# Two-layer trunk with RWKV time mixing, a gating unit and feed-forward blocks

A Trainium2 kernel in Tile, and a series of changes to it. Each change is traced through the code, then its result is given.

The kernel keeps 512 tokens of width 1024 in four row tiles and passes them through an RWKV block, a gating unit and feed-forward blocks. Most projections split each operand into a high and a low part, and `mm3` adds three matmuls into one PSUM bank. In `rwkv`, the string `PLAN` sets the order in which the four head groups go through projection, `early`, `front`, `v_proj`, `back`, `scan` and `finish`, with some intermediates staged through DRAM tiles. SBUF tiles share a fixed number of slots per tag, for example seven for `e2` and two for `f0`, and each PSUM bank is a tag with one buffer. Data dependences between tiles and the release of slots order the engines; no semaphore is written by hand.

## The inputs

The reference program's inputs, by name, type and shape:

~~~text
x: float32 [1, 512, 1024]
norm_gains: float32 [2, 4, 1024]
rwkv_mix: float32 [1, 6, 1024]
rwkv_w_rkv: float32 [1, 3, 1024, 1024]
rwkv_w0: float32 [1, 1024]
rwkv_w1: float32 [1, 1024, 64]
rwkv_w2: float32 [1, 64, 1024]
rwkv_a0: float32 [1, 1024]
rwkv_a1: float32 [1, 1024, 64]
rwkv_a2: float32 [1, 64, 1024]
rwkv_g1: float32 [1, 1024, 160]
rwkv_g2: float32 [1, 160, 1024]
rwkv_k_k: float32 [1, 1024]
rwkv_k_a: float32 [1, 1024]
rwkv_r_k: float32 [1, 16, 64]
rwkv_gn_w: float32 [1, 1024]
rwkv_gn_b: float32 [1, 1024]
rwkv_w_o: float32 [1, 1024, 1024]
sgu_w_in: float32 [1, 1024, 2048]
sgu_b_in: float32 [1, 2048]
sgu_ln_w: float32 [1, 1024]
sgu_ln_b: float32 [1, 1024]
sgu_ws: float32 [1, 8, 128, 128]
sgu_bs: float32 [1, 8, 128]
sgu_w_out: float32 [1, 1024, 1024]
ffn_w_gate: float32 [2, 1024, 2816]
ffn_w_up: float32 [2, 1024, 2816]
ffn_w_down: float32 [2, 2816, 1024]
~~~

## The kernel

This version passes the check below. Parts that the changes do not touch are left out, as marked.

~~~python
from contextlib import ExitStack
import concourse.bass as bass
import concourse.tile as tile
from concourse import mybir
from concourse.masks import make_identity
F32 = mybir.dt.float32
F32R = mybir.dt.float32r
I32 = mybir.dt.int32
AF = mybir.ActivationFunctionType
ALU = mybir.AluOpType
P = 128
T = 512
D = 1024
KT = D // P
TT = T // P
H2 = 8
C = 64
NC = T // C
DFF = 2816
NJ = DFF // P
RMS_EPS = 1e-6
GN_EPS = 64e-5
LN_EPS = 1e-5
LN_HALF = -0.6931471805599453
BANKS_RWKV = dict(pa=(0,), pl=(1, 2), pt=(3, 4), pb=(5, 6), pe=(0, 7, 3, 4), us=(0,), yp=(7,), mp=(5,), pf=(6,),
                  h0=(0, 1, 2, 3), h1=(4, 7, 5, 6), tr=(1, 2))
BANKS = dict(pa=(3, 0, 4, 7), pb=(1, 2, 5, 6), h0=(1, 2, 5, 6), h1=(3, 0, 4, 7), tr=(1, 2, 5, 6))
SLOTS = 17
E2 = 7
PLAN = "P0 P1 E0 P2 E1 P3 E2 E3 X0 F0 V0 V1 F1 B0 V2 V3 S0 F2 B1 N0 S1 F3 B2 N1 S2 B3 N2 S3 N3".split()
XSLOTS = 13
DECAY = 0.5 * 0.6065306597126334
class Trunk:
    def __init__(self, ctx, tc, ins, out):
        self.ctx, self.tc, self.nc = ctx, tc, tc.nc
        self.i = ins
        self.out = out
        nc = tc.nc
        ep = ctx.enter_context
        self.const = ep(tc.tile_pool(name="const", bufs=1))
        self.wp = ep(tc.tile_pool(name="wp", bufs=2))
        self.xp = ep(tc.tile_pool(name="xp", bufs=TT))
        self.f0p = ep(tc.tile_pool(name="f0p", bufs=2))
        self.gp = ep(tc.tile_pool(name="gp", bufs=2))
        self.sm = ep(tc.tile_pool(name="sm", bufs=4))
        self.sp = ep(tc.tile_pool(name="sp", bufs=1))
        self.wx, self.nw = None, 0
        self.side = nc.vector
        self.ps = ep(tc.tile_pool(name="ps", bufs=1, space=bass.MemoryType.PSUM))
        self.tags, self.turn = BANKS_RWKV, {}
        self.ident = self.const.tile([P, P], F32, name="ident")
        make_identity(nc, self.ident)
    def bank(self, tag, name):
        use = self.tags[tag]
        n = self.turn.get(use, 0)
        self.turn[use] = n + 1
        return self.ps.tile([P, 512], F32, name=name, tag=f"b{use[n % len(use)]}", bufs=1)
    def pa(self, name="pa"):
        return self.bank("pa", name)
    def pb(self, name="pb"):
        return self.bank("pb", name)
    def accs(self, half):
        return [self.bank("h1" if half else "h0", "acc") for _ in range(TT)]
    def slot(self, shape, dt, name, tag="s"):
        if tag == "x":
            return self.sx.tile(shape, dt, name=name, tag="x", bufs=XSLOTS)
        return self.sp.tile(shape, dt, name=name, tag="s", bufs=SLOTS)
    def split(self, hi, lo, src):
        self.nc.scalar.copy(hi, src)
        self.nc.vector.tensor_tensor(lo, src, hi.bitcast(F32), op=ALU.subtract)
    def weight(self, src, pool=False):
        nc = self.nc
        shape = [P] + list(src.shape[1:])
        raw = self.wp.tile(shape, F32, name="wraw", tag="wraw", bufs=2)
        nc.sync.dma_start(out=raw, in_=src)
        self.nw += 1
        wp = self.wx if self.wx and self.nw % 2 else self.wp
        hi = wp.tile(shape, F32R, name="whi", tag="whi", bufs=2)
        lo = wp.tile(shape, F32R, name="wlo", tag="wlo", bufs=2)
        if pool:
            nc.scalar.copy(hi, raw)
            nc.gpsimd.tensor_tensor(lo, raw, hi.bitcast(F32), op=ALU.subtract)
        else:
            self.split(hi, lo, raw)
        return hi, lo
    def mm3(self, out, lhs, rhs, start, stop):
        mm = self.nc.tensor.matmul
        mm(out, lhs[0], rhs[0], start=start, stop=False)
        mm(out, lhs[0], rhs[1], start=False, stop=False)
        mm(out, lhs[1], rhs[0], start=False, stop=stop)
    def rsqrt(self, ss, n, scale, eps):
        nc, sm = self.nc, self.sm
        v = nc.vector
        a = sm.tile([P, n], F32, name="nr_a", tag="nr_a")
        v.tensor_scalar(a, ss, scale, eps, op0=ALU.mult, op1=ALU.add)
        h = sm.tile([P, n], I32, name="nr_h", tag="nr_h")
        v.tensor_scalar(h, a.bitcast(I32), 1, None, op0=ALU.arith_shift_right)
        y = sm.tile([P, n], F32, name="nr_y", tag="nr_y")
        v.tensor_scalar(y.bitcast(I32), h, -1.0, float(0x5F3759DF), op0=ALU.mult, op1=ALU.add)
        t = sm.tile([P, n], F32, name="nr_t", tag="nr_t")
# ... lines 101 to 105 left out
    def bcast_row(self, row):
        t = self.gp.tile([P, D], F32, name="gain", tag="gain", bufs=2)
        self.nc.gpsimd.dma_start(out=t, in_=row.partition_broadcast(P))
        return t
    def small(self, name):
        return self.sm.tile([P, 1], F32, name=name, tag=name, bufs=6 if name in ("rc", "rh") else 4)
    def sumsq(self, src, junk):
        s = self.small("ss")
        self.nc.scalar.activation(junk, src, AF.Square, accum_out=s)
        return s
    def part(self, s, scale, eps):
        g = self.side
        c, h = self.small("rc"), self.small("rh")
        g.tensor_scalar(c, s, scale, eps, op0=ALU.mult, op1=ALU.add)
        g.tensor_scalar(h, s, -0.5 * scale, -0.5 * eps, op0=ALU.mult, op1=ALU.add)
        return c, h
    def rsqrt1(self, s, part, scale):
        nc, v = self.nc, self.nc.vector
        c, h = part
        r, m, y, t = (self.small(n) for n in ("rr", "rm", "ry", "rt"))
        nc.scalar.activation(r, s, AF.Sqrt, scale=scale, bias=c[:, 0:1])
        self.side.tensor_scalar(m, s, -0.5 * scale, h[:, 0:1], op0=ALU.mult, op1=ALU.add)
        v.reciprocal(r, r)
        v.scalar_tensor_tensor(t, r, m[:, 0:1], r, op0=ALU.mult, op1=ALU.mult)
        v.scalar_tensor_tensor(y, t, 1.5, r, op0=ALU.add, op1=ALU.mult)
        return y
    def rows_T(self, xt, sums, bank):
        nc = self.nc
        y = self.rsqrt1(sums[1], self.part(sums[0], 1.0 / D, RMS_EPS), 1.0 / D)
        dg = self.sm.tile([P, P], F32, name="dg", tag="dg", bufs=2)
        nc.vector.tensor_scalar(dg, self.ident, y[:, 0:1], None, op0=ALU.mult)
        for q in range(2):
            pt = bank("ptr")
            for j in range(4):
                kt = q * 4 + j
                nc.tensor.matmul(pt[:, j * P:(j + 1) * P], xt[:, kt * P:(kt + 1) * P], dg, start=True, stop=True)
            for j in range(4):
                yield q * 4 + j, pt[:, j * P:(j + 1) * P]
    def prenorm(self, col):
        hT = []
        def step(tt, xt, sums):
            if not hT:
                hT.extend(self.slot([P, 2, T], F32R, "hT") for _ in range(KT))
            tok = slice(tt * P, (tt + 1) * P)
            for kt, src in self.rows_T(xt, sums, lambda n: self.bank("tr", n)):
                g = self.vec[col][:, kt:kt + 1]
                hi, lo = hT[kt][:, 0, tok], hT[kt][:, 1, tok]
                self.nc.scalar.activation(hi, src, AF.Copy, scale=g)
                self.nc.vector.scalar_tensor_tensor(lo, src, g, hi.bitcast(F32), op0=ALU.mult, op1=ALU.subtract)
        return hT, step
    def start_x(self, xts, step):
        for tt in range(TT):
            junk = self.sm.tile([P, D], F32, name="hn", tag="hn", bufs=2)
            step(tt, xts[tt], [self.sumsq(xts[tt][:, c:c + 512], junk[:, c:c + 512]) for c in (0, 512)])
    def out_proj(self, acts, wrows, nk, row, xts, store=None, tail=6, step=None):
# ... lines 161 to 165 left out
        for half in range(2):
            cols = slice(half * 512, half * 512 + 512)
            acc = self.accs(half)
            def mms(k, tt, w):
                tok = slice(tt * P, (tt + 1) * P)
                hi, lo = acts(k)
                self.mm3(acc[tt], (hi[:, tok], lo[:, tok]), w, k == 0, k == nk - 1)
            def unit(u):
                hi, lo = self.weight(wrows(u)[:, :, cols])
                return [(hi[:, j, :], lo[:, j, :]) for j in range(2)]
# ... lines 176 to 186 left out
            for tt in range(TT):
                hn = self.sm.tile([P, D], F32, name="hn", tag="hn", bufs=2)
                lo, hi = hn[:, 0:512], hn[:, 512:1024]
                s = self.sumsq(acc[tt], lo)
                if half == 0:
                    if tt % 2 == 0:
                        ft = self.f0p.tile([P, 2, 512], F32, name="f0", tag="f0", bufs=2)
# ... lines 194 to 211 left out
    def ffn(self, li, xts, hT, store=None, step=None):
# ... lines 213 to 218 left out
        for j in range(NJ):
# ... lines 220 to 224 left out
            for a, b in halves:
                for w, acc in zip(ws, pp):
                    for kt in range(KT):
                        self.mm3(acc[:, a:b], (w[0][:, kt, :], w[1][:, kt, :]),
                                 (hT[kt][:, 0, a:b], hT[kt][:, 1, a:b]), kt == 0, kt == KT - 1)
            sg = self.fp.tile([P, T], F32, name="sg", tag="sg", bufs=1)
            nc.scalar.activation(sg, pp[0], AF.Silu)
            nc.vector.tensor_tensor(sg, sg, pp[1], op=ALU.mult)
            act = self.slot([P, 2, T], F32R, "act", "x" if j < XSLOTS else "s")
            self.split(act[:, 0, :], act[:, 1, :], sg)
            acts.append(act)
        self.out_proj(lambda k: (acts[k][:, 0, :], acts[k][:, 1, :]), lambda u: wd[u], NJ, gains[li, 3], xts, store, tail=6, step=step)
    def load_features(self):
        nc, i = self.nc, self.i
        names = [("mix", i["rwkv_mix"][0].rearrange("c (k p) -> (c k) p", p=P), 48)]
        for n in ("rwkv_w0", "rwkv_a0", "rwkv_k_k", "rwkv_k_a"):
            names.append((n, i[n][0].rearrange("(k p) -> k p", p=P), KT))
        names.append(("rwkv_r_k", i["rwkv_r_k"][0].rearrange("(k h) n -> k (h n)", h=2), KT))
        names.append(("b_in", i["sgu_b_in"][0, 0:D].rearrange("(k p) -> k p", p=P), KT))
        for li in range(2):
            for n in (0, 2):
                names.append((f"g{li}{n}", i["norm_gains"][li, n].rearrange("(k p) -> k p", p=P), KT))
        rows = self.sm.tile([P, D], F32, name="frows", tag="hn", bufs=2)[:, 0:P]
        self.vec, at = {}, 0
        vecT = self.const.tile([P, P], F32, name="vecT")
        for n, src, cnt in names:
            nc.sync.dma_start(out=rows[at:at + cnt, :], in_=src)
            self.vec[n] = vecT[:, at:at + cnt]
            at += cnt
        pt = self.pa("vt")
        nc.tensor.transpose(pt[:, 0:P], rows, self.ident)
        nc.vector.tensor_copy(vecT, pt[:, 0:P])
    def rwkv(self, nxt):
        nc, i, tc = self.nc, self.i, self.tc
        v, a, g = nc.vector, nc.scalar, nc.gpsimd
        mm = nc.tensor.matmul
        with ExitStack() as ctx:
            ep = ctx.enter_context
            rp = ep(tc.tile_pool(name="rp", bufs=1))
            dp = ep(tc.tile_pool(name="dp", bufs=1, space=bass.MemoryType.DRAM))
            Vd = dp.tile([T, D], F32, name="Vd")
            sa = [dp.tile([2, P, 2, T], F32, name="sa") for _ in range(4)]
            sb = [dp.tile([P, 2, NC, 2, C], F32, name="sb") for _ in range(4)]
            od = dp.tile([KT, P, T], F32, name="od")
            def e(name, shape=(P, T), dt=F32):
                return rp.tile(list(shape), dt, name=name, tag="e", bufs=2)
            def el(name, shape=(P, T), dt=F32):
                return rp.tile(list(shape), dt, name=name, tag="el", bufs=2)
            def e2(name, shape=(P, 2, T), dt=F32):
                return rp.tile(list(shape), dt, name=name, tag="e2", bufs=E2)
            def s4(name, shape, dt=F32):
                return self.slot(shape, dt, name)
            def xslot(name, shape, dt=F32):
                return self.xp.tile(shape, dt, name=name, tag="x", bufs=TT)
            def gslot(name, shape):
                return self.gp.tile(shape, F32, name=name, tag="gain", bufs=2)
            mk2 = rp.tile([P, 2, C], F32, name="mk2")
            g.memset(mk2, 1.0)
            for r in (0, 64):
                for j, op in ((0, ALU.is_gt), (1, ALU.is_ge)):
                    g.affine_select(out=mk2[r:r + 64, j, :], in_=mk2[r:r + 64, j, :], compare_op=op,
                                    fill=0.0, base=0, pattern=[[1, C]], channel_multiplier=-1)
            rmask = rp.tile([P, NC, C], mybir.dt.bfloat16, name="rmask")
            g.memset(rmask, 1.0)
            g.memset(rmask[:, :, 0:1], 0.0)
            bones = rp.tile([P, P], F32, name="bones")
            g.memset(bones, 0.0)
            g.memset(bones[0:64, 0:64], 1.0)
            g.memset(bones[64:128, 64:128], 1.0)
            halfb = rp.tile([P, 2, KT], F32, name="halfb")
            v.tensor_scalar(halfb[:, 0, :], self.vec["rwkv_w0"], 0.5, None, op0=ALU.mult)
            v.tensor_scalar(halfb[:, 1, :], self.vec["rwkv_a0"], -0.5, None, op0=ALU.mult)
            hka = rp.tile([P, 2, KT], F32, name="hka")
            v.tensor_scalar(hka[:, 0, :], self.vec["rwkv_k_a"], -1.0, None, op0=ALU.mult)
            v.tensor_scalar(hka[:, 1, :], self.vec["rwkv_k_a"], -1.0, 2.0, op0=ALU.mult, op1=ALU.add)
            nkk = rp.tile([P, KT], F32, name="nkk")
            v.tensor_scalar(nkk, self.vec["rwkv_k_k"], -1.0, None, op0=ALU.mult)
            lnh = rp.tile([P, 1], F32, name="lnh")
            g.memset(lnh, LN_HALF)
            hsel = rp.tile([P, 2], F32, name="hsel")
# ... lines 305 to 308 left out
            id32 = rp.tile([P, 32], F32, name="id32")
            g.memset(id32, 0.0)
            for r in range(0, P, 32):
                a.copy(id32[r:r + 32], self.ident[r:r + 32, r:r + 32])
            bdT = rp.tile([P, 16, 2, C], F32, name="bdT")
            g.memset(bdT, 0.0)
            x0 = [self.xp.tile([P, D], F32, name="x", tag="x", bufs=TT) for _ in range(TT)]
            for t in range(TT):
                nc.sync.dma_start(out=x0[t], in_=i["x"][0, t * P:(t + 1) * P, :])
            w1 = s4("w1", [P, KT, 2, 64])
# ... lines 319 to 321 left out
            for t in h:
                g.memset(t[:, :, 0:1], 0.0)
            def to_h(tt, xt, sums):
                for kt, src in self.rows_T(xt, sums, lambda n: self.bank("pl", n)):
                    dst = h[kt // 2][:, kt % 2, 1 + tt * P:1 + (tt + 1) * P]
                    gn = self.vec["g00"][:, kt:kt + 1]
                    if kt % 2:
                        a.activation(dst, src, AF.Copy, scale=gn)
                    else:
                        v.tensor_scalar(dst, src, gn, None, op0=ALU.mult)
# ... lines 332 to 335 left out
            omix = rp.tile([P, 48], F32, name="omix")
# ... lines 337 to 339 left out
            def mixed(c, kt):
                t = e("xs")
                a.activation(t, hk(kt), AF.Copy, scale=omixv(c, kt))
                v.scalar_tensor_tensor(t, hs(kt), mixv(c, kt), t, op0=ALU.mult, op1=ALU.add)
                return t
            def mixed_split(c, nx):
                r = []
                for kt in range(KT):
                    t = mixed(c, kt)
                    if kt < nx:
                        s = xslot("xsx", [P, 2, T], F32R)
                    else:
                        s = s4("xsp", [P, 2, T], F32R)
                    self.split(s[:, 0, :], s[:, 1, :], t)
                    r.append(s)
                return r
# ... lines 356 to 371 left out
            hid = rp.tile([P, 2, T], F32R, name="hid")
            self.split(hid[:, 0, :], hid[:, 1, :], hf)
            def feat_proj(w, xs, p):
                acc = self.bank("pl", "proj")
                hi, lo = self.weight(w.rearrange("(kt p) n -> p kt n", p=P)[:, :, p * P:(p + 1) * P], pool=True)
                for kt in range(KT):
                    self.mm3(acc, (hi[:, kt, :], lo[:, kt, :]), (xs[kt][:, 0, :], xs[kt][:, 1, :]), kt == 0, kt == KT - 1)
                return acc
            def kr_proj(b):
                o = []
                for w, xs, n in ((wrkv[1], xk, "k"), (wrkv[0], xr, "r")):
                    t = e2(n)
                    for q in q2:
                        a.copy(t[:, q, :], feat_proj(w, xs, 2 * b + q))
                    o.append(t)
                return o
            sg = rp.tile([P, 2, T], F32R, name="sg")
            sgb = rp.tile([96, T], F32R, name="sgb")
            def g_hidden():
# ... lines 391 to 406 left out
                sgf = e("sgf")
                a.activation(sgf, accA, AF.Tanh, scale=0.5)
                v.tensor_scalar(sgf, sgf, 0.5, 0.5, op0=ALU.mult, op1=ALU.add)
                self.split(sg[:, 0, :], sg[:, 1, :], sgf)
                sb = e("sgbf")
                a.copy(sb[0:32], accB[32:64])
                v.tensor_tensor(sb[0:32], sb[0:32], accB[0:32], op=ALU.add)
                a.activation(sb[0:32], sb[0:32], AF.Tanh, scale=0.5)
                v.tensor_scalar(sb[0:32], sb[0:32], 0.5, 0.5, op0=ALU.mult, op1=ALU.add)
                a.copy(sgb[0:32], sb[0:32])
                a.copy(sgb[32:64], sb[0:32])
                v.tensor_tensor(sgb[64:96], sb[0:32], sgb[0:32].bitcast(F32), op=ALU.subtract)
            def v_proj(xs, qts):
                for qt in qts:
                    cols = slice(qt * 256, qt * 256 + 256)
                    acc = [self.pb("v") for _ in range(2)]
                    for u in range(2):
                        hi, lo = self.weight(wrkv[2].rearrange("(u j p) n -> u p j n", p=P, j=4)[u][:, :, cols])
                        for j in range(4):
                            kt = 4 * u + j
                            for tt in range(TT):
                                tok = slice(tt * P, (tt + 1) * P)
                                self.mm3(acc[tt // 2][:, (tt % 2) * 256:(tt % 2) * 256 + 256],
                                         (xs[kt][:, 0, tok], xs[kt][:, 1, tok]), (hi[:, j, :], lo[:, j, :]),
                                         kt == 0 and tt % 2 == 0, kt == KT - 1 and tt % 2 == 1)
                    for n in range(2):
                        t = e("vev")
                        a.copy(t, acc[n])
                        nc.sync.dma_start(out=Vd.rearrange("(n j p) f -> n p j f", p=P, j=2)[n][:, :, cols],
                                          in_=t.rearrange("p (j f) -> p j f", j=2))
            fv = lambda n, p: self.vec[n][:, p:p + 1]
            def small_split(name, src_fn, b):
                raw = rp.tile([P, 2 * P], F32, name=name, tag="ss_raw", bufs=1)
                src_fn(raw, slice(b * 2 * P, (b + 1) * 2 * P))
                hi = rp.tile([P, 2 * P], F32R, name=name + "h", tag="ss_hi", bufs=2)
                lo = rp.tile([P, 2 * P], F32R, name=name + "l", tag="ss_lo", bufs=2)
                self.split(hi, lo, raw)
                return hi, lo
            def load_wa2(raw, cs):
                nc.sync.dma_start(out=raw[0:64], in_=i["rwkv_w2"][0][:, cs])
                nc.sync.dma_start(out=raw[64:128], in_=i["rwkv_a2"][0][:, cs])
            def load_g2(raw, cs):
                nc.sync.dma_start(out=raw, in_=i["rwkv_g2"][0][0:P, cs])
            flat = lambda t: t.rearrange("p q t -> p (q t)")
            full = lambda t: t.rearrange("p b r -> p (b r)")[:, 0:1024].rearrange("p (t s) -> p t s", s=32)
            diag = lambda t: t[:, :, 0:512].rearrange("p b (t s) -> p b t s", s=32)
            def early(b, k, r):
                wh, wl = small_split("wa2", load_wa2, b)
                pc = rp.tile([P, 2, NC], F32, name="pc", tag="pc", bufs=4)
                pr = lambda q: 2 * b + q
                fcs = lambda q: slice(q * P, (q + 1) * P)
                tw, ta = (self.f0p.tile([P, 2, T], F32, name=n, tag="f0", bufs=2) for n in ("tw", "ta"))
                for q in q2:
                    acc = self.bank("pe", "w")
                    self.mm3(acc, (wh[0:64, fcs(q)], wl[0:64, fcs(q)]), (hid[0:64, 0, :], hid[0:64, 1, :]), True, True)
                    a.activation(tw[:, q, :], acc, AF.Tanh, scale=0.5, bias=halfb[:, 0, pr(q):pr(q) + 1])
                for q in q2:
                    acc = self.bank("pe", "a")
                    self.mm3(acc, (wh[64:128, fcs(q)], wl[64:128, fcs(q)]), (hid[64:128, 0, :], hid[64:128, 1, :]), True, True)
                    a.activation(ta[:, q, :], acc, AF.Tanh, scale=-0.5, bias=halfb[:, 1, pr(q):pr(q) + 1])
                v.tensor_scalar(flat(tw), flat(tw), 1.0, None, op0=ALU.add)
                cum = gslot("cum", [P, 2, T])
                for q in q2:
                    v.tensor_tensor_scan(cum[:, q], rmask.rearrange("p c t -> p (c t)"), tw[:, q], 0.0, op0=ALU.mult, op1=ALU.add)
                Pp = e2("Pp", (P, 2, NC, C + 1))
                Ppf = Pp.rearrange("p q c t -> p (q c) t")
                g.memset(Ppf[:, :, 0:1], 1.0)
                a.activation(Ppf[:, :, 1:C + 1], flat(cum).rearrange("p (c t) -> p c t", t=C), AF.Exp, scale=-DECAY)
                Pi = cum
                a.activation(flat(Pi), flat(cum), AF.Exp, scale=DECAY, bias=lnh[:, 0:1])
                v.tensor_copy(pc, Pp[:, :, :, C])
                kp = gslot("kp", [P, 2, T])
                for q in q2:
                    v.tensor_scalar(kp[:, q, :], ta[:, q, :], hka[:, 0, pr(q):pr(q) + 1], hka[:, 1, pr(q):pr(q) + 1],
                                    op0=ALU.mult, op1=ALU.add)
                g.tensor_tensor(flat(kp), flat(kp), flat(k), op=ALU.mult)
                ri = tw
                for q in q2:
                    a.activation(ri[:, q, :], k[:, q, :], AF.Square, scale=fv("rwkv_k_k", pr(q)))
                    ssp = self.bank("pe", "ssp")
                    mm(ssp, bones, ri[:, q, :], start=True, stop=True)
                    v.tensor_scalar(ri[:, q, :], ssp, 1e-24, None, op0=ALU.max)
                a.activation(flat(ri), flat(ri), AF.Ln)
                a.activation(flat(ri), flat(ri), AF.Exp, scale=-0.5)
                kk = k
                for q in q2:
                    v.scalar_tensor_tensor(kk[:, q, :], k[:, q, :], nkk[:, pr(q):pr(q) + 1], ri[:, q, :], op0=ALU.mult, op1=ALU.mult)
                sv = lambda t: flat(t).rearrange("p (c t) -> p c t", t=C)
                ma = ri
                v.tensor_tensor(sv(ma), sv(kk), Ppf[:, :, 0:C], op=ALU.mult)
                v.scalar_tensor_tensor(flat(kk), flat(ta), -1.0, flat(kk), op0=ALU.add, op1=ALU.mult)
                v.tensor_tensor(flat(kk), flat(kk), flat(Pi), op=ALU.mult)
                bps = self.bank("pe", "bps")
                for q in q2:
                    v.scalar_tensor_tensor(ta[:, q, :], r[:, q, :], fv("rwkv_r_k", pr(q)), kp[:, q, :], op0=ALU.mult, op1=ALU.mult)
                    for c in range(NC):
                        tt, par = c // 2, c % 2
                        mm(bps[par * 64:par * 64 + 64, (tt * 2 + q) * 2:(tt * 2 + q) * 2 + 2], ta[:, q, c * C:(c + 1) * C],
                           hsel, start=True, stop=True)
                BN = rp.tile([P, TT, 2, 2], F32, name="bn", tag="bn", bufs=4)
                v.tensor_copy(BN.rearrange("p t q h -> p (t q h)"), bps[:, 0:16])
                g.tensor_tensor(sv(r), sv(r), Ppf[:, :, 1:C + 1], op=ALU.mult)
                g.tensor_tensor(flat(kp), flat(kp), flat(Pi), op=ALU.mult)
                nc.sync.dma_start(out=sa[b][0], in_=ma)
                nc.sync.dma_start(out=sa[b][1], in_=r)
                for hd in range(2):
                    for n, t in ((hd, kk), (1 - hd, kp)):
                        nc.sync.dma_start(out=sb[b][head[hd], :, :, n, :].rearrange("p q c t -> p (q c) t"), in_=sv(t)[head[hd]])
                return dict(pc=pc, BN=BN)
            def front(b, o):
                pc = o["pc"]
                MV, ST, BX = {}, {}, {}
                for hh in range(2):
                    st = ST[hh] = e2("ST", (P, 2, 4, 2, C))
                    nc.sync.dma_start(out=st.rearrange("p q c n t -> p q (c n t)"),
                                      in_=sb[b][:, :, 4 * hh:4 * hh + 4].rearrange("p q c n t -> p q (c n t)"))
                    for q in q2:
                        mv = MV[hh, q] = s4("MV", [P, 2, 4, 2, C])
                        for hd in range(2):
                            for n in range(2):
                                nc.sync.dma_start(out=mv[head[hd], n, :, hd],
                                                  in_=sa[b][n, head[hd], q, 4 * hh * C:4 * hh * C + 4 * C].rearrange("p (c t) -> p c t", t=C))
                LA = e2("LA", (P, 2, NC, C))
                Dm = self.f0p.tile([P, 2, 528], F32, name="Dm", tag="f0", bufs=2)
                for hd in range(2):
                    g.memset(LA[64 * hd + 32:64 * hd + 64, :, :, 0:32], 0.0)
                g.memset(full(Dm), 0.0)
                g.memset(Dm.rearrange("p b r -> p (b r)")[:, 0:1024:33], 1.0)
                for hh, q in units:
                    st, mv = ST[hh][:, q], MV[hh, q]
                    bx = BX[hh, q] = s4("BX", [P, 4, 3, C])
                    for hd in range(2):
                        rows, other = head[hd], head[1 - hd]
                        lm = self.bank("pl", "lm")
                        for cc in range(4):
                            mm(lm[:, cc * P:(cc + 1) * P], st[rows, cc].rearrange("p n t -> p (n t)"), mv[rows, :, cc, hd, :], start=True, stop=True)
                        lv = lm.rearrange("p (c a t) -> p c a t", c=4, a=2)
                        la = LA[:, q, 4 * hh:4 * hh + 4]
                        v.tensor_tensor(mv[other, :, :, hd].rearrange("p a c t -> p c a t"), lv[other],
                                        mk2[other].unsqueeze(1).broadcast_to([64, 4, 2, C]), op=ALU.mult)
                        for z, x in ((64 * hd, 0), (64 * hd + 32, 32)):
                            a.copy(la[z:z + 32, :, x:C], lv[z:z + 32, :, 0, x:C])
                        a.copy(bx[rows, :, 1, :], lv[rows, :, 1, :])
                    g.tensor_tensor(bx[:, :, 1, :], bx[:, :, 1, :], mk2[:, 1:2, :].broadcast_to([P, 4, C]), op=ALU.mult)
                    sf = st.rearrange("p c n t -> p c (n t)")
                    g.tensor_tensor(sf, sf, pc[:, q, 4 * hh:4 * hh + 4].unsqueeze(2).broadcast_to([P, 4, 2 * C]), op=ALU.mult)
                    pt = self.bank("pl", "bkt")
                    for cc in range(4):
                        nc.tensor.transpose(pt[:, cc * P:(cc + 1) * P], sf[:, cc], self.ident)
                    a.copy(bx[:, :, 0:3:2, :], pt.rearrange("p (c h f) -> p c h f", c=4, h=2))
                o.update(MV=MV, BX=BX, LA=LA, Dm=Dm)
            def back(b, o):
                MV, BX, LA, Dm = (o[n] for n in ("MV", "BX", "LA", "Dm"))
                LX = e2("LX", (P, 2, 528))
                v.transpose(full(LX), LA.rearrange("p q c (x t) -> p t (q c x)", x=2))
                LAu = LA.rearrange("p q c t -> p (q c) t")
                LAs = LA.rearrange("p q c (x t) -> p (q c) x t", t=16)
                g.tensor_tensor(LAs, LAs, m16.unsqueeze(1).unsqueeze(3).broadcast_to([P, 16, 4, 16]), op=ALU.mult)
                LXd, Dmd = diag(LX), diag(Dm)
                for j in range(15):
                    n = 15 - j
                    tm = rp.tile([P, 2, 64], F32, name="tm", tag="tm", bufs=1)
                    tv = tm[:, :, 0:n * (j + 1)].rearrange("p b (i c) -> p b i c", c=j + 1)
                    v.tensor_tensor(tv, LXd[:, :, j + 1:16, j:j + 1].broadcast_to([P, 2, n, j + 1]),
                                    Dmd[:, :, j:j + 1, 0:j + 1].broadcast_to([P, 2, n, j + 1]), op=ALU.mult)
                    v.tensor_tensor(Dmd[:, :, j + 1:16, 0:j + 1], Dmd[:, :, j + 1:16, 0:j + 1], tv, op=ALU.add)
                Dt = e2("Dt", (P, 16, 2, 32))
                Dn = self.sm.tile([P, 16, 2, 32], F32, name="hn", tag="hn", bufs=2)
                v.transpose(Dn.rearrange("p u x s -> p s (u x)"), full(Dm).rearrange("p t s -> p s t"))
                v.transpose(Dt.rearrange("p u x t -> p t (u x)"), full(Dm))
                MVt = {}
                for hh in range(2):
                    mt = e2("MVt", (P, 2, 4, P))
                    for q in q2:
                        pt = self.bank("pl", "mvt")
                        for cc in range(4):
                            nc.tensor.transpose(pt[:, cc * P:(cc + 1) * P], MV[hh, q][:, 0, cc].rearrange("p h t -> p (h t)"),
                                                self.ident)
                        MVt[hh, q] = mt[:, q]
                        a.copy(mt[:, q].rearrange("p c f -> p (c f)"), pt)
                quarters = [(64 * hd + 32 * x, hd, x) for hd in q2 for x in q2]
                Qp = self.bank("pt", "Qp")
                for u in range(16):
                    for z, hd, x in quarters:
                        mm(Qp[z:z + 32, u * 32:(u + 1) * 32], LAu[z:z + 32, u, 32 * x:32 * x + 32], Dn[z:z + 32, u, x, :],
                           start=True, stop=True)
                Qs = el("Qs", (P, 16, 32))
                v.tensor_tensor(Qs, Qp.rearrange("p (u s) -> p u s", s=32), id32.unsqueeze(1).broadcast_to([P, 16, 32]), op=ALU.add)
                Np = self.bank("pt", "Np")
                Tp = self.bank("pt", "Tp")
                for u in range(16):
                    for z, hd, x in quarters:
                        if x == 0:
                            mm(Np[z:z + 32, u * 32:(u + 1) * 32], Dt[z:z + 32, u, x, :], Qs[z:z + 32, u, :], start=True, stop=True)
                for u in range(16):
                    for z, hd, x in quarters:
                        mm(Tp[z:z + 32, u * 32:(u + 1) * 32], Qs[z:z + 32, u, :], Dt[z:z + 32, u, x, :], start=True, stop=True)
                Dn2 = el("Dn2", (P, 16, 32))
                for z in (0, 64):
                    a.copy(Dn2[z:z + 32].rearrange("p u s -> p (u s)"), Np[z:z + 32, :])
                for z, hd, x in quarters:
                    (a.copy if x else v.tensor_copy)(bdT[z:z + 32, :, hd, 32 * x:32 * x + 32],
                                                     Tp[z:z + 32, :].rearrange("p (u t) -> p u t", t=32))
                Q2p = self.bank("pt", "Q2p")
                for u in range(16):
                    for z in (0, 64):
# ... lines 613 to 641 left out
            def scan(b, o):
                MV, pc = o["MV"], o["pc"]
                Y = xslot("Y", [P, TT, 2, P])
                def new_su(c):
                    su = rp.tile([P, 2, 2, C], F32, name="su", tag="su", bufs=5)
                    vv = Vd[c * C:(c + 1) * C, 2 * b * P:2 * b * P + 2 * P].rearrange("t (q h v) -> t q h v", q=2, h=2)
                    for hd in range(2):
                        nc.sync.dma_start(out=su[64 * (1 - hd):64 * (1 - hd) + 64, :, hd, :], in_=vv[:, :, hd, :])
                        if c == 0:
                            g.memset(su[64 * hd:64 * hd + 64, :, hd, :], 0.0)
                    return su
# ... lines 653 to 680 left out
            def group_norm(b, o, Y, tts):
# ... lines 682 to 688 left out
                mu = self.sm.tile([P, n4], F32, name="mu", tag="mu", bufs=2)
# ... lines 690 to 692 left out
                sq = self.sm.tile([P, n4, C], F32, name="hn", tag="hn", bufs=2)
                a.activation(sq.rearrange("p q v -> p (q v)"), yf.rearrange("p t f -> p (t f)"), AF.Square)
                va = self.sm.tile([P, n4], F32, name="va", tag="va", bufs=2)
# ... lines 696 to 698 left out
                Vn = self.sm.tile([P, n, 2, 2, C], F32, name="hn", tag="hn", bufs=2)
# ... lines 700 to 710 left out
            def finish(b, o, Y):
                for tts in ((0, 1), (2, 3)) if b == 3 else ((0, 1, 2, 3),):
                    group_norm(b, o, Y, tts)
                fs = slice(b * 2 * P, (b + 1) * 2 * P)
                gh, gl = small_split("g2", load_g2, b)
                raw = rp.tile([96, 2 * P], F32, name="g2r", tag="ss_raw", bufs=1)
                for r in (0, 32, 64):
                    nc.sync.dma_start(out=raw[r:r + 32], in_=i["rwkv_g2"][0][P:160, fs])
                gx = rp.tile([96, 2 * P], F32R, name="g2x", tag="g2x", bufs=1)
                a.copy(gx, raw)
                v.tensor_tensor(gx[32:64], raw[32:64], gx[32:64].bitcast(F32), op=ALU.subtract)
                obs = []
                for q in range(2):
                    fc = slice(q * P, (q + 1) * P)
                    gps = self.bank("pf", "gate")
                    self.mm3(gps, (gh[:, fc], gl[:, fc]), (sg[:, 0, :], sg[:, 1, :]), True, False)
                    mm(gps, gx[:, fc], sgb, start=False, stop=True)
                    ob = e("ob")
                    obs.append(ob)
                    a.copy(ob, gps)
                    yt = self.bank("pf", "yt")
                    for tt in range(TT):
                        nc.tensor.transpose(yt[:, tt * P:(tt + 1) * P], Y[:, tt, q, :], self.ident)
                    v.tensor_tensor(ob, yt, ob, op=ALU.mult)
                    if b < 3:
                        nc.sync.dma_start(out=od[2 * b + q], in_=ob)
                return obs
# ... lines 738 to 740 left out
            for n in PLAN:
# ... lines 742 to 760 left out
                else:
                    OB = finish(b, ops[b], Y[b])
            oT = {}
            def acts(k):
                if k not in oT:
                    if k < 6 and k % 2 == 0:
                        oraw = s4("oraw", [P, 2, T])
                        nc.sync.dma_start(out=oraw, in_=od[k:k + 2].rearrange("q p t -> p q t"))
                        oT["raw"] = [oraw[:, 0, :], oraw[:, 1, :]]
                    oT[k] = s4("oT", [P, 2, T], F32R)
                    self.split(oT[k][:, 0, :], oT[k][:, 1, :], OB[k - 6] if k >= 6 else oT["raw"][k % 2])
                return oT[k][:, 0, :], oT[k][:, 1, :]
            xts = [self.xp.tile([P, D], F32, name="x", tag="x", bufs=TT) for _ in range(TT)]
# ... lines 774 to 779 left out
    def sgu(self, xts, hT, step):
# ... lines 781 to 796 left out
        for half in range(2):
# ... lines 798 to 808 left out
            for tt in range(TT):
                v.tensor_tensor(vt[tt][:, hc], acc[tt], bv[:, hc], op=ALU.add)
                s = self.sm.tile([P, 1], F32, name="vs", tag="vs", bufs=8)
# ... lines 812 to 814 left out
        for tt in range(TT):
            mu = self.sm.tile([P, 2], F32, name="lmu", tag="lmu")
            v.tensor_tensor(mu[:, 0:1], sums[0][tt], sums[1][tt], op=ALU.add)
            v.tensor_scalar(mu[:, 1:2], mu[:, 0:1], -1.0 / D, None, op0=ALU.mult)
            junk = self.sm.tile([P, D], F32, name="hn", tag="hn", bufs=2)
# ... lines 820 to 833 left out
        for m in range(8):
# ... lines 835 to 837 left out
            t = self.fp.tile([P, T], F32, name="sg", tag="sg", bufs=1)
# ... lines 839 to 846 left out
def build(tc, ins, out, only=None):
    with ExitStack() as ctx:
# ... lines 849 to 854 left out
        else:
            xts = [k.xp.tile([P, D], F32, name="x", tag="x", bufs=TT) for t in range(TT)]
            for t in range(TT):
                nc.sync.dma_start(out=xts[t], in_=ins["x"][0, t * P:(t + 1) * P, :])
        if only != "rwkv":
            k.tags = BANKS
            k.fp = ctx.enter_context(tc.tile_pool(name="fp", bufs=1))
            k.wx = ctx.enter_context(tc.tile_pool(name="wx", bufs=2))
            k.sx = ctx.enter_context(tc.tile_pool(name="sx", bufs=1))
        def begin(col, hT):
            if hT is None:
                hT, step = k.prenorm(col)
                k.start_x(xts, step)
            return hT
# ... lines 869 to 881 left out
_INS = ["x", "norm_gains", "rwkv_mix", "rwkv_w_rkv", "rwkv_w0", "rwkv_w1", "rwkv_w2", "rwkv_a0", "rwkv_a1", "rwkv_a2",
# ... lines 883 to 885 left out
_OUTS = [((1, 512, 1024), "float32")]
def kernel(**inputs):
# ... lines 888 to 892 left out
    for name in _INS:
        arr = np.ascontiguousarray(inputs[name])
        arrays[f"in_{name}_dram"] = arr
        ins[name] = nc.dram_tensor(f"in_{name}_dram", arr.shape, mybir.dt.from_np(arr.dtype), kind="ExternalInput").ap()
    outs = [nc.dram_tensor(f"out_{n}_dram", shape, mybir.dt.from_np(np.dtype(dt)), kind="ExternalOutput").ap()
# ... lines 898 to 903 left out
~~~

## The check

Each version is built for the chip and then run in the instruction-level simulator with its race detector on. The run must end, and the outputs must be finite and agree with the reference within bounds. A version can fail by a data race (a PSUM bank conflict among them), a semaphore race, a deadlock, NaN or inf, wrong values, a read of memory that it has not written, or a refusal by the build. The simulator fills memory that was never written with NaN and refuses most reads of bytes that still belong to an earlier tile. Tile gives a tile its slot at its first write; tiles of one tag take their slots in the order in which the code first writes them, while other ready work may be reordered; a deadlock over slots is found when the kernel is built.

## Change 1, to the kernel above

~~~diff
--- before.py
+++ after.py
@@ -455,7 +455,7 @@
                 pc = rp.tile([P, 2, NC], F32, name="pc", tag="pc", bufs=4)
                 pr = lambda q: 2 * b + q
                 fcs = lambda q: slice(q * P, (q + 1) * P)
-                tw, ta = (self.f0p.tile([P, 2, T], F32, name=n, tag="f0", bufs=2) for n in ("tw", "ta"))
+                tw, ta = e2("tw"), e2("ta")
                 for q in q2:
                     acc = self.bank("pe", "w")
                     self.mm3(acc, (wh[0:64, fcs(q)], wl[0:64, fcs(q)]), (hid[0:64, 0, :], hid[0:64, 1, :]), True, True)
@@ -475,7 +475,7 @@
                 Pi = cum
                 a.activation(flat(Pi), flat(cum), AF.Exp, scale=DECAY, bias=lnh[:, 0:1])
                 v.tensor_copy(pc, Pp[:, :, :, C])
-                kp = gslot("kp", [P, 2, T])
+                kp = e2("kp")
                 for q in q2:
                     v.tensor_scalar(kp[:, q, :], ta[:, q, :], hka[:, 0, pr(q):pr(q) + 1], hka[:, 1, pr(q):pr(q) + 1],
                                     op0=ALU.mult, op1=ALU.add)
~~~

The change takes `tw`, `ta` and `kp` in `early` from tag `e2` instead of tags `f0` and `gain`, with `E2` left at 7. Two things are to be checked: whether `kp` finds a free `e2` slot at its first write beside `tw`, `ta`, `Pp` and the `k` and `r` tiles `PLAN` keeps live, and whether each `e2` tile's last reader can run before a later tile needs its slot.

`PLAN` begins `P0 P1 E0`, and `kr_proj` writes one `k` and one `r` tile per call, so four `e2` slots are taken when the first `early` starts. `tw` and `ta` make six, and the memset of `Pp` makes seven, which is `E2`. The first write of `kp`, `v.tensor_scalar(kp[:, q, :], ta[:, q, :], ...`, is an eighth tile and must wait for a release.

The first `k` is read by `g.tensor_tensor(flat(kp), flat(kp), flat(k), op=ALU.mult)`, which needs `kp`. `kk = k` overwrites that tile, so it waits for this read; `ma`, in the tile of `tw`, is computed from `kk` and stored afterwards, so `tw` stays. `ta` is a source of `kp`. The first `r` is read together with `kp` and then overwritten with `Pp` as the other source, so both stay. The second `k` and `r` are for `E1`, whose `tw` follows `kp` in tag `e2`. All seven holders wait for `kp`, and `kp` waits for one of them: the build deadlocks.

Verdict: it deadlocks.

Result: the version deadlocked.

~~~text
DeadlockException: Deadlock detected!
Tile Dm_2786 (needed by I-2789, InstMemset from kernel.py::533) is waiting for a slot of tag 'f0' of pool 'f0p' (bufs=2); all of that tag's slots are held by Dm_1507, Dm_1877.
Tile g2_3340 (needed by I-3341, InstDMACopy from kernel.py::449) is waiting for a slot of tag 'ss_raw' of pool 'rp' (bufs=1); all of that tag's slots are held by wa2_1343.
Tile wa2h_1346 (needed by I-1348, InstTensorCopy from kernel.py::69) is waiting for a slot of tag 'ss_hi' of pool 'rp' (bufs=2); all of that tag's slots are held by wa2h_1042, wa2h_1259.
Tile xsx_1433 (needed by I-1434, InstTensorCopy from kernel.py::69) is waiting for a slot of tag 'x' of pool 'xp' (bufs=4); all of that tag's slots are held by xsx_469, xsx_475, xsx_481, xsx_487.
[cut]
~~~

## Change 2, to the kernel above

~~~diff
--- before.py
+++ after.py
@@ -527,6 +527,7 @@
                                 nc.sync.dma_start(out=mv[head[hd], n, :, hd],
                                                   in_=sa[b][n, head[hd], q, 4 * hh * C:4 * hh * C + 4 * C].rearrange("p (c t) -> p c t", t=C))
                 LA = e2("LA", (P, 2, NC, C))
+                LX = self.f0p.tile([P, 2, 528], F32, name="LX", tag="f0", bufs=2)
                 Dm = self.f0p.tile([P, 2, 528], F32, name="Dm", tag="f0", bufs=2)
                 for hd in range(2):
                     g.memset(LA[64 * hd + 32:64 * hd + 64, :, :, 0:32], 0.0)
@@ -554,10 +555,9 @@
                     for cc in range(4):
                         nc.tensor.transpose(pt[:, cc * P:(cc + 1) * P], sf[:, cc], self.ident)
                     a.copy(bx[:, :, 0:3:2, :], pt.rearrange("p (c h f) -> p c h f", c=4, h=2))
-                o.update(MV=MV, BX=BX, LA=LA, Dm=Dm)
+                o.update(MV=MV, BX=BX, LA=LA, LX=LX, Dm=Dm)
             def back(b, o):
-                MV, BX, LA, Dm = (o[n] for n in ("MV", "BX", "LA", "Dm"))
-                LX = e2("LX", (P, 2, 528))
+                MV, BX, LA, LX, Dm = (o[n] for n in ("MV", "BX", "LA", "LX", "Dm"))
                 v.transpose(full(LX), LA.rearrange("p q c (x t) -> p t (q c x)", x=2))
                 LAu = LA.rearrange("p q c t -> p (q c) t")
                 LAs = LA.rearrange("p q c (x t) -> p (q c) x t", t=16)
~~~

The change allocates `LX` in `front` from tag `f0`, passes it to `back` through `o`, and drops the `e2` allocation in `back`. Two things are to be checked: whether one of the two `f0` slots is free when `back` first writes `LX`, given the `Dm` tiles that `PLAN` has live by then, and whether `v.transpose` into `full(LX)` writes every element that is read through `diag(LX)`.

A slot is given at the first write, not at the `tile()` call. Of its two `f0` tiles `front` writes only `Dm`, first by `g.memset(full(Dm), 0.0)`; `LX` is first written in `back` by `v.transpose(full(LX), ...`. `PLAN` runs `F0`, `F1`, then `B0`, so the `f0` writes come as the first `Dm`, the second `Dm`, then the first `LX`. Tag `f0` has `bufs=2`, and both slots are gone. The first `Dm` is last read by the two `v.transpose` calls into `Dn` and `Dt`, which follow the 15-trip loop, and that loop reads `LXd`. The second `Dm` is read in `B1`, whose own `LX` comes after the first `LX` in the tag. `LX` waits for a `Dm`, and each `Dm` waits for `LX`: the build deadlocks.

`full(LX)` covers flat elements 0 to 1023. In the printed lines `LXd` is read only at rows up to 15 and columns up to 14, and the highest such element is 528 + 480 + 14 = 1022. Everything read there would be written, so the slots decide.

Verdict: it deadlocks.

Result: the version deadlocked.

~~~text
DeadlockException: Deadlock detected!
Tile su_2706 (needed by I-2707, InstDMACopy from kernel.py::649) is waiting for a slot of tag 'su' (without tag= or offset=, a tile's tag is its name) of pool 'rp' (bufs=5); all of that tag's slots are held by su_2633, su_2638, su_2655, su_2672, su_2689.
Tile g2_4702 (needed by I-4703, InstDMACopy from kernel.py::449) is waiting for a slot of tag 'ss_raw' of pool 'rp' (bufs=1); all of that tag's slots are held by g2r_4097.
Tile g2x_4101 (needed by I-4102, InstTensorCopy from kernel.py::720) is waiting for a slot of tag 'g2x' (without tag= or offset=, a tile's tag is its name) of pool 'rp' (bufs=1); all of that tag's slots are held by g2x_3351.
[cut]
~~~

## Change 3, to the kernel above

~~~diff
--- before.py
+++ after.py
@@ -455,7 +455,7 @@
                 pc = rp.tile([P, 2, NC], F32, name="pc", tag="pc", bufs=4)
                 pr = lambda q: 2 * b + q
                 fcs = lambda q: slice(q * P, (q + 1) * P)
-                tw, ta = (self.f0p.tile([P, 2, T], F32, name=n, tag="f0", bufs=2) for n in ("tw", "ta"))
+                tw, ta = e2("tw"), e2("ta")
                 for q in q2:
                     acc = self.bank("pe", "w")
                     self.mm3(acc, (wh[0:64, fcs(q)], wl[0:64, fcs(q)]), (hid[0:64, 0, :], hid[0:64, 1, :]), True, True)
@@ -465,7 +465,7 @@
                     self.mm3(acc, (wh[64:128, fcs(q)], wl[64:128, fcs(q)]), (hid[64:128, 0, :], hid[64:128, 1, :]), True, True)
                     a.activation(ta[:, q, :], acc, AF.Tanh, scale=-0.5, bias=halfb[:, 1, pr(q):pr(q) + 1])
                 v.tensor_scalar(flat(tw), flat(tw), 1.0, None, op0=ALU.add)
-                cum = gslot("cum", [P, 2, T])
+                cum = e2("cum")
                 for q in q2:
                     v.tensor_tensor_scan(cum[:, q], rmask.rearrange("p c t -> p (c t)"), tw[:, q], 0.0, op0=ALU.mult, op1=ALU.add)
                 Pp = e2("Pp", (P, 2, NC, C + 1))
@@ -475,7 +475,7 @@
                 Pi = cum
                 a.activation(flat(Pi), flat(cum), AF.Exp, scale=DECAY, bias=lnh[:, 0:1])
                 v.tensor_copy(pc, Pp[:, :, :, C])
-                kp = gslot("kp", [P, 2, T])
+                kp = e2("kp")
                 for q in q2:
                     v.tensor_scalar(kp[:, q, :], ta[:, q, :], hka[:, 0, pr(q):pr(q) + 1], hka[:, 1, pr(q):pr(q) + 1],
                                     op0=ALU.mult, op1=ALU.add)
@@ -527,6 +527,7 @@
                                 nc.sync.dma_start(out=mv[head[hd], n, :, hd],
                                                   in_=sa[b][n, head[hd], q, 4 * hh * C:4 * hh * C + 4 * C].rearrange("p (c t) -> p c t", t=C))
                 LA = e2("LA", (P, 2, NC, C))
+                LX = self.f0p.tile([P, 2, 528], F32, name="LX", tag="f0", bufs=2)
                 Dm = self.f0p.tile([P, 2, 528], F32, name="Dm", tag="f0", bufs=2)
                 for hd in range(2):
                     g.memset(LA[64 * hd + 32:64 * hd + 64, :, :, 0:32], 0.0)
@@ -554,10 +555,9 @@
                     for cc in range(4):
                         nc.tensor.transpose(pt[:, cc * P:(cc + 1) * P], sf[:, cc], self.ident)
                     a.copy(bx[:, :, 0:3:2, :], pt.rearrange("p (c h f) -> p c h f", c=4, h=2))
-                o.update(MV=MV, BX=BX, LA=LA, Dm=Dm)
+                o.update(MV=MV, BX=BX, LA=LA, LX=LX, Dm=Dm)
             def back(b, o):
-                MV, BX, LA, Dm = (o[n] for n in ("MV", "BX", "LA", "Dm"))
-                LX = e2("LX", (P, 2, 528))
+                MV, BX, LA, LX, Dm = (o[n] for n in ("MV", "BX", "LA", "LX", "Dm"))
                 v.transpose(full(LX), LA.rearrange("p q c (x t) -> p t (q c x)", x=2))
                 LAu = LA.rearrange("p q c t -> p (q c) t")
                 LAs = LA.rearrange("p q c (x t) -> p (q c) x t", t=16)
~~~

The change moves `tw`, `ta`, `cum` and `kp` in `early` to tag `e2`, and allocates `LX` in `front` from tag `f0` for use in `back`. Two things are to be checked: whether the seven `e2` slots cover all tiles live together during `early`, including `k` and `r` of the next group, and whether `LX` gets an `f0` slot at its first write beside the live `Dm` tiles.

`P0 P1 E0` opens `PLAN`, so two `k` and two `r` tiles hold four `e2` slots when the first `early` begins. `tw`, `ta` and `cum` bring the count to seven, which is `E2`. `g.memset(Ppf[:, :, 0:1], 1.0)` then first writes `Pp`, an eighth tile. `cum` is read by the `AF.Exp` activation that writes `Ppf[:, :, 1:C + 1]`, so it waits for `Pp`. `tw` later holds `ma`, a product with `Ppf`. `ta` is a source of `kp`, which follows `Pp` in the tag. The first `k` is multiplied by `kp`, and the first `r` by `Ppf`. The second `k` and `r` belong to `E1`, whose `tw` also follows `Pp`. No holder can be released, and the build deadlocks.

`LX` is a second fault. `F0` and `F1` each write a `Dm`, filling both `f0` slots before `B0` writes `LX`; the first `Dm` is last read after `LXd`, and the second belongs to `B1`. It is not reached, because `LX` is transposed from `LA`, an `e2` tile that comes after `Pp`.

Verdict: it deadlocks.

Result: the version deadlocked.

~~~text
DeadlockException: Deadlock detected!
Tile gain_4984 (needed by I-4985, InstDMACopy from kernel.py::108) is waiting for a slot of tag 'gain' (without tag= or offset=, a tile's tag is its name) of pool 'gp' (bufs=2); all of that tag's slots are held by gain_1478, gain_1480.
Tile g2_3341 (needed by I-3342, InstDMACopy from kernel.py::449) is waiting for a slot of tag 'ss_raw' of pool 'rp' (bufs=1); all of that tag's slots are held by wa2_1343.
Tile wa2h_1346 (needed by I-1348, InstTensorCopy from kernel.py::69) is waiting for a slot of tag 'ss_hi' of pool 'rp' (bufs=2); all of that tag's slots are held by wa2h_1042, wa2h_1259.
Tile xsx_1433 (needed by I-1434, InstTensorCopy from kernel.py::69) is waiting for a slot of tag 'x' of pool 'xp' (bufs=4); all of that tag's slots are held by xsx_469, xsx_475, xsx_481, xsx_487.
[cut]
~~~

## Change 4, to the kernel above

~~~diff
--- before.py
+++ after.py
@@ -276,8 +276,6 @@
                 return self.slot(shape, dt, name)
             def xslot(name, shape, dt=F32):
                 return self.xp.tile(shape, dt, name=name, tag="x", bufs=TT)
-            def gslot(name, shape):
-                return self.gp.tile(shape, F32, name=name, tag="gain", bufs=2)
             mk2 = rp.tile([P, 2, C], F32, name="mk2")
             g.memset(mk2, 1.0)
             for r in (0, 64):
@@ -455,7 +453,7 @@
                 pc = rp.tile([P, 2, NC], F32, name="pc", tag="pc", bufs=4)
                 pr = lambda q: 2 * b + q
                 fcs = lambda q: slice(q * P, (q + 1) * P)
-                tw, ta = (self.f0p.tile([P, 2, T], F32, name=n, tag="f0", bufs=2) for n in ("tw", "ta"))
+                tw, ta = e2("tw"), e2("ta")
                 for q in q2:
                     acc = self.bank("pe", "w")
                     self.mm3(acc, (wh[0:64, fcs(q)], wl[0:64, fcs(q)]), (hid[0:64, 0, :], hid[0:64, 1, :]), True, True)
@@ -465,7 +463,7 @@
                     self.mm3(acc, (wh[64:128, fcs(q)], wl[64:128, fcs(q)]), (hid[64:128, 0, :], hid[64:128, 1, :]), True, True)
                     a.activation(ta[:, q, :], acc, AF.Tanh, scale=-0.5, bias=halfb[:, 1, pr(q):pr(q) + 1])
                 v.tensor_scalar(flat(tw), flat(tw), 1.0, None, op0=ALU.add)
-                cum = gslot("cum", [P, 2, T])
+                cum = e2("cum")
                 for q in q2:
                     v.tensor_tensor_scan(cum[:, q], rmask.rearrange("p c t -> p (c t)"), tw[:, q], 0.0, op0=ALU.mult, op1=ALU.add)
                 Pp = e2("Pp", (P, 2, NC, C + 1))
@@ -475,7 +473,7 @@
                 Pi = cum
                 a.activation(flat(Pi), flat(cum), AF.Exp, scale=DECAY, bias=lnh[:, 0:1])
                 v.tensor_copy(pc, Pp[:, :, :, C])
-                kp = gslot("kp", [P, 2, T])
+                kp = e2("kp")
                 for q in q2:
                     v.tensor_scalar(kp[:, q, :], ta[:, q, :], hka[:, 0, pr(q):pr(q) + 1], hka[:, 1, pr(q):pr(q) + 1],
                                     op0=ALU.mult, op1=ALU.add)
@@ -527,6 +525,7 @@
                                 nc.sync.dma_start(out=mv[head[hd], n, :, hd],
                                                   in_=sa[b][n, head[hd], q, 4 * hh * C:4 * hh * C + 4 * C].rearrange("p (c t) -> p c t", t=C))
                 LA = e2("LA", (P, 2, NC, C))
+                LX = self.f0p.tile([P, 2, 528], F32, name="LX", tag="f0", bufs=2)
                 Dm = self.f0p.tile([P, 2, 528], F32, name="Dm", tag="f0", bufs=2)
                 for hd in range(2):
                     g.memset(LA[64 * hd + 32:64 * hd + 64, :, :, 0:32], 0.0)
@@ -554,10 +553,9 @@
                     for cc in range(4):
                         nc.tensor.transpose(pt[:, cc * P:(cc + 1) * P], sf[:, cc], self.ident)
                     a.copy(bx[:, :, 0:3:2, :], pt.rearrange("p (c h f) -> p c h f", c=4, h=2))
-                o.update(MV=MV, BX=BX, LA=LA, Dm=Dm)
+                o.update(MV=MV, BX=BX, LA=LA, LX=LX, Dm=Dm)
             def back(b, o):
-                MV, BX, LA, Dm = (o[n] for n in ("MV", "BX", "LA", "Dm"))
-                LX = e2("LX", (P, 2, 528))
+                MV, BX, LA, LX, Dm = (o[n] for n in ("MV", "BX", "LA", "LX", "Dm"))
                 v.transpose(full(LX), LA.rearrange("p q c (x t) -> p t (q c x)", x=2))
                 LAu = LA.rearrange("p q c t -> p (q c) t")
                 LAs = LA.rearrange("p q c (x t) -> p (q c) x t", t=16)
~~~

The change removes `gslot`, moves `tw`, `ta`, `cum` and `kp` to tag `e2`, and hands `back` an `LX` allocated in `front` from tag `f0`. Two things are to be checked: whether an `f0` slot is free when `back` first writes `LX` after the `Dm` tiles of the preceding fronts, and whether `Pp` and `kp` find `e2` slots while earlier `e2` tiles are still to be read.

`front` writes `Dm` but not `LX`; `LX` is first written in `back` by `v.transpose(full(LX), ...`. `PLAN` puts `F0` and `F1` before `B0`, so two `Dm` tiles fill the two `f0` slots first. The first `Dm` is last read after the loop that reads `LXd`, and the second is read in `B1`, whose `LX` follows in the tag. No slot comes free for `LX`: this is a fault, but the source of that transpose is `LA`, an `e2` tile, and tag `e2` stops earlier.

At `E0` the steps `P0` and `P1` hold four `e2` slots with two `k` and two `r` tiles. `tw`, `ta` and `cum` fill the remaining three of `E2 = 7`, and `Pp` is the eighth tile. `cum` is the source of the `AF.Exp` activation into `Pp`. `tw` becomes `ma`, a product with `Ppf`; `ta` feeds `kp`, which follows `Pp`; the first `k` waits for `kp`, and the first `r` for `Ppf`. The second pair waits for `E1`, behind `Pp` in the tag. The circle is closed at `Pp`, and the build deadlocks.

Verdict: it deadlocks.

Result: the version deadlocked.

~~~text
DeadlockException: Deadlock detected!
Tile gain_4984 (needed by I-4985, InstDMACopy from kernel.py::108) is waiting for a slot of tag 'gain' (without tag= or offset=, a tile's tag is its name) of pool 'gp' (bufs=2); all of that tag's slots are held by gain_1478, gain_1480.
Tile g2_3341 (needed by I-3342, InstDMACopy from kernel.py::447) is waiting for a slot of tag 'ss_raw' of pool 'rp' (bufs=1); all of that tag's slots are held by wa2_1343.
Tile wa2h_1346 (needed by I-1348, InstTensorCopy from kernel.py::69) is waiting for a slot of tag 'ss_hi' of pool 'rp' (bufs=2); all of that tag's slots are held by wa2h_1042, wa2h_1259.
Tile xsx_1433 (needed by I-1434, InstTensorCopy from kernel.py::69) is waiting for a slot of tag 'x' of pool 'xp' (bufs=4); all of that tag's slots are held by xsx_469, xsx_475, xsx_481, xsx_487.
[cut]
~~~

## Change 5, to the kernel above

~~~diff
--- before.py
+++ after.py
@@ -452,10 +452,10 @@
             diag = lambda t: t[:, :, 0:512].rearrange("p b (t s) -> p b t s", s=32)
             def early(b, k, r):
                 wh, wl = small_split("wa2", load_wa2, b)
-                pc = rp.tile([P, 2, NC], F32, name="pc", tag="pc", bufs=4)
+                pc = self.sm.tile([P, 2, NC], F32, name="pc", tag="pc", bufs=4)
                 pr = lambda q: 2 * b + q
                 fcs = lambda q: slice(q * P, (q + 1) * P)
-                tw, ta = (self.f0p.tile([P, 2, T], F32, name=n, tag="f0", bufs=2) for n in ("tw", "ta"))
+                tw, ta = e2("tw"), e2("ta")
                 for q in q2:
                     acc = self.bank("pe", "w")
                     self.mm3(acc, (wh[0:64, fcs(q)], wl[0:64, fcs(q)]), (hid[0:64, 0, :], hid[0:64, 1, :]), True, True)
~~~

The change takes `pc` from pool `sm` instead of `rp`, still with four buffers, and takes `tw` and `ta` in `early` from tag `e2` instead of tag `f0`. Two things are to be checked: whether the seven `e2` slots hold `tw`, `ta` and `Pp` beside the `k` and `r` tiles live at each `early`, and whether each `pc` keeps its slot until `scan` has read it.

At `E0` the steps `P0` and `P1` hold two `k` and two `r` tiles; `tw`, `ta` and `Pp` make seven, and `E2 = 7`. `cum` and `kp` stay in the two `gain` slots, so `early` asks for no eighth `e2` tile. It then runs to its own last readers: `ma`, `r` and `kk` leave by `nc.sync.dma_start`, `ta` is read by the matmuls into `bps`, and `Pp` by the product with `r`. None of these needs `P2`, so five slots come back. `P2` takes two and `E1` three, again seven beside the second pair; `P3` and `E2` repeat this count, and `E3` needs five. Every request follows releases that do not depend on it.

`pc` is requested once per `early`, four times in all, with `bufs=4` under tag `pc` of pool `sm`. Four tiles have four slots, so none is handed on. `front` and `scan` take `pc` from `o`, and each reads the slot that `v.tensor_copy(pc, Pp[:, :, :, C])` filled. Each tile is 2 × 8 × 4 = 64 bytes per partition.

Verdict: it passes the check.

Result: the version passed the check.

## Change 6, on top of change 5

~~~diff
--- before.py
+++ after.py
@@ -276,8 +276,6 @@
                 return self.slot(shape, dt, name)
             def xslot(name, shape, dt=F32):
                 return self.xp.tile(shape, dt, name=name, tag="x", bufs=TT)
-            def gslot(name, shape):
-                return self.gp.tile(shape, F32, name=name, tag="gain", bufs=2)
             mk2 = rp.tile([P, 2, C], F32, name="mk2")
             g.memset(mk2, 1.0)
             for r in (0, 64):
@@ -452,7 +450,7 @@
             diag = lambda t: t[:, :, 0:512].rearrange("p b (t s) -> p b t s", s=32)
             def early(b, k, r):
                 wh, wl = small_split("wa2", load_wa2, b)
-                pc = self.sm.tile([P, 2, NC], F32, name="pc", tag="pc", bufs=4)
+                pc = rp.tile([P, 2, NC], F32, name="pc", tag="pc", bufs=4)
                 pr = lambda q: 2 * b + q
                 fcs = lambda q: slice(q * P, (q + 1) * P)
                 tw, ta = e2("tw"), e2("ta")
@@ -465,7 +463,7 @@
                     self.mm3(acc, (wh[64:128, fcs(q)], wl[64:128, fcs(q)]), (hid[64:128, 0, :], hid[64:128, 1, :]), True, True)
                     a.activation(ta[:, q, :], acc, AF.Tanh, scale=-0.5, bias=halfb[:, 1, pr(q):pr(q) + 1])
                 v.tensor_scalar(flat(tw), flat(tw), 1.0, None, op0=ALU.add)
-                cum = gslot("cum", [P, 2, T])
+                cum = e2("cum")
                 for q in q2:
                     v.tensor_tensor_scan(cum[:, q], rmask.rearrange("p c t -> p (c t)"), tw[:, q], 0.0, op0=ALU.mult, op1=ALU.add)
                 Pp = e2("Pp", (P, 2, NC, C + 1))
@@ -475,7 +473,7 @@
                 Pi = cum
                 a.activation(flat(Pi), flat(cum), AF.Exp, scale=DECAY, bias=lnh[:, 0:1])
                 v.tensor_copy(pc, Pp[:, :, :, C])
-                kp = gslot("kp", [P, 2, T])
+                kp = e2("kp")
                 for q in q2:
                     v.tensor_scalar(kp[:, q, :], ta[:, q, :], hka[:, 0, pr(q):pr(q) + 1], hka[:, 1, pr(q):pr(q) + 1],
                                     op0=ALU.mult, op1=ALU.add)
@@ -527,6 +525,7 @@
                                 nc.sync.dma_start(out=mv[head[hd], n, :, hd],
                                                   in_=sa[b][n, head[hd], q, 4 * hh * C:4 * hh * C + 4 * C].rearrange("p (c t) -> p c t", t=C))
                 LA = e2("LA", (P, 2, NC, C))
+                LX = self.f0p.tile([P, 2, 528], F32, name="LX", tag="f0", bufs=2)
                 Dm = self.f0p.tile([P, 2, 528], F32, name="Dm", tag="f0", bufs=2)
                 for hd in range(2):
                     g.memset(LA[64 * hd + 32:64 * hd + 64, :, :, 0:32], 0.0)
~~~

The change returns `pc` to pool `rp`, removes `gslot`, moves `cum` and `kp` to tag `e2`, and adds an `f0` tile `LX` in `front`, while `back` keeps its own `LX`. Two things are to be checked: whether the `LX` tile in `front` leaves the `f0` slots for `Dm` undisturbed, and whether seven `e2` slots cover every tile live at once through `early`.

The `LX` tile of `front` is never written: `back` still runs `LX = e2("LX", (P, 2, 528))`, and the `o.update` line passes no `LX`. A slot is given at the first write, so that tile takes none. In `front` and the printed lines of `back`, tag `f0` then serves only `Dm`: two slots for `F0` and `F1`, and `B0` stands before `F2` in `PLAN` to return the first. This place holds in itself.

`tw` and `ta` are in `e2` already in the version it starts from. `P0` and `P1` hold four of seven slots with two `k` and two `r` tiles; `tw` and `ta` make six, and `cum`, written by `v.tensor_tensor_scan`, makes seven. `Pp` is the eighth. `cum` is read by the `AF.Exp` activation that fills `Pp`. `tw` is reused for `ma`, which multiplies by `Ppf`. `ta` feeds `kp`, later in the tag than `Pp`; the first `k` waits for that `kp`, and the first `r` for `Ppf`. The second `k` and `r` wait for `E1`, whose `tw` also follows `Pp`. All seven wait on `Pp`, and the build deadlocks.

Verdict: it deadlocks.

Result: the version deadlocked.

~~~text
DeadlockException: Deadlock detected!
Tile Dm_2789 (needed by I-2792, InstMemset from kernel.py::532) is waiting for a slot of tag 'f0' of pool 'f0p' (bufs=2); all of that tag's slots are held by Dm_1508, Dm_1879.
Tile gain_4988 (needed by I-4989, InstDMACopy from kernel.py::108) is waiting for a slot of tag 'gain' (without tag= or offset=, a tile's tag is its name) of pool 'gp' (bufs=2); all of that tag's slots are held by gain_1478, gain_1480.
Tile g2_3343 (needed by I-3344, InstDMACopy from kernel.py::447) is waiting for a slot of tag 'ss_raw' of pool 'rp' (bufs=1); all of that tag's slots are held by wa2_1343.
Tile wa2h_1346 (needed by I-1348, InstTensorCopy from kernel.py::69) is waiting for a slot of tag 'ss_hi' of pool 'rp' (bufs=2); all of that tag's slots are held by wa2h_1042, wa2h_1259.
[cut]
~~~
